# A change to a kernel

A Trainium2 kernel in raw Bass. Each change is traced through the code before it is run; then its result is given, and at the end why.

## The inputs

From the reference program:

~~~python
D_MODEL = 2048
BATCH = 1
SEQ = 256
DEPTH = 1
A_HEADS = 16
A_HEAD_DIM = 128
IDX_HEADS = 16
IDX_DIM = 64
INDEX_TOPK_MAX = 256
B_HEADS = 16
Q_LORA = 512
KV_LORA = 512
QK_NOPE = 128
QK_ROPE = 64
V_HEAD = 128
ROPE_THETA = 10000.0
D_FF = 5632
CONV_W = 3
PLE_DIM = 256
N_BRANCH = 2
Q_BLOCK = 128
DEEPNORM_ALPHA = (2.0 * DEPTH) ** 0.25
DEEPNORM_BETA = (8.0 * DEPTH) ** -0.25
LN_EPS = 1e-5
RMS_EPS = 1e-6
NEG = -1e30
SPLITS = (
    A_HEADS * A_HEAD_DIM,
    A_HEAD_DIM,
    A_HEAD_DIM,
    IDX_HEADS * IDX_DIM,
    IDX_DIM,
    IDX_HEADS,
    Q_LORA,
    KV_LORA,
    QK_ROPE,
    N_BRANCH * D_MODEL,
)
D_IN = sum(SPLITS)
kernel_name = "hybrid_dsa_mla_convffn_deepnorm_block"
_drawn_inputs = setup_inputs
def setup_inputs(seed: int = 0) -> dict:
    key = jax.random.key(seed)
    ks = jax.random.split(key, 24)
    f32 = jnp.float32
    nrm = lambda k, shape, fan_in, gain=1.0: jax.random.normal(k, shape, f32) * (gain * fan_in ** -0.5)
    L = DEPTH
    return {
        'x': jax.random.normal(ks[0], (BATCH, SEQ, D_MODEL), f32),
        'p': jax.random.normal(ks[1], (DEPTH, BATCH, SEQ, PLE_DIM), f32),
        'w_in': nrm(ks[2], (L, D_MODEL, D_IN), D_MODEL),
        'q_a_norm': 1.0 + 0.02 * jax.random.normal(ks[3], (L, Q_LORA), f32),
        'kv_a_norm': 1.0 + 0.02 * jax.random.normal(ks[4], (L, KV_LORA), f32),
        'w_uq': nrm(ks[5], (L, Q_LORA, B_HEADS, QK_NOPE + QK_ROPE), Q_LORA),
        'w_uk': nrm(ks[6], (L, KV_LORA, B_HEADS, QK_NOPE), KV_LORA),
        'w_uv': nrm(ks[7], (L, KV_LORA, B_HEADS, V_HEAD), KV_LORA),
        'w_branch_a': nrm(ks[8], (L, A_HEADS * A_HEAD_DIM, D_MODEL), A_HEADS * A_HEAD_DIM),
        'w_branch_b': nrm(ks[9], (L, B_HEADS * V_HEAD, D_MODEL), B_HEADS * V_HEAD),
        'w_o': nrm(ks[10], (L, D_MODEL, D_MODEL), D_MODEL, DEEPNORM_BETA),
        'ln1_g': 1.0 + 0.02 * jax.random.normal(ks[11], (L, D_MODEL), f32),
        'ln1_b': 0.02 * jax.random.normal(ks[12], (L, D_MODEL), f32),
        'w_up': nrm(ks[13], (L, D_MODEL, 2 * D_FF), D_MODEL),
        'conv_w': nrm(ks[14], (L, CONV_W, 2 * D_FF), CONV_W),
        'conv_b': 0.02 * jax.random.normal(ks[15], (L, 2 * D_FF), f32),
        'w_down': nrm(ks[16], (L, D_FF, D_MODEL), D_FF, DEEPNORM_BETA),
        'w_pg': nrm(ks[17], (L, D_MODEL, D_MODEL), D_MODEL),
        'b_pg': 0.02 * jax.random.normal(ks[18], (L, D_MODEL), f32),
        'w_pe': nrm(ks[19], (L, PLE_DIM, D_MODEL), PLE_DIM),
        'ln2_g': 1.0 + 0.02 * jax.random.normal(ks[20], (L, D_MODEL), f32),
        'ln2_b': 0.02 * jax.random.normal(ks[21], (L, D_MODEL), f32),
    }
def setup_inputs(seed=0):
    import zlib
    import numpy as np
    out = dict(_drawn_inputs(seed))
    spreads = {}
    factors = {'q_a_norm': 8.0,
     'kv_a_norm': 8.0,
     'ln1_g': 3.007,
     'ln1_b': 2.985,
     'conv_b': 7.559,
     'b_pg': 64.0,
     'ln2_g': 8.28,
     'ln2_b': 7.958}
    for name, (base, spread) in spreads.items():
        noise = np.random.default_rng([zlib.crc32(name.encode()), seed]).standard_normal(out[name].shape)
        drawn = base * np.exp(spread * noise) if base else spread * noise
        out[name] = __import__('jax').numpy.asarray(drawn.astype(out[name].dtype))
    for name, factor in factors.items():
        out[name] = (out[name] * factor).astype(out[name].dtype)
    return out
~~~

## The kernel

This version passes the check below. Parts that the changes do not touch are left out, as marked.

~~~python
from contextlib import ExitStack
import numpy as np
import concourse.bass as bass
from concourse import mybir
F32 = mybir.dt.float32
F32R = mybir.dt.float32r
ALU = mybir.AluOpType
ACT = mybir.ActivationFunctionType
AX_X = mybir.AxisListType.X
P = 128
S = 256
D = 2048
HEADS = 16
HD = 128
ROPE = 64
LORA = 512
TOPK = 64
FF = 5632
PLE = 256
ALPHA = 2.0 ** 0.25
LN_EPS = 1e-5
RMS_EPS = 1e-6
NEG = -1e30
# ... lines 24 to 26 left out
AHEAD = 3
BLK = 8
UNIT = BLK * P
DT = D // P
FT = FF // P
LT = LORA // P
N_FEAT = 20
T_KIDX, T_WIDX, T_KA, T_VA, T_QIDX, T_CQ, T_CKV = 0, 1, 2, 3, 4, 12, 16
SC = P + S
BLOCKS = ((0, 0, P), (1, P, S))
U_FEAT, U_QA, U_UQ, U_UK, U_UV = 2 * N_FEAT, 2 * DT, 12, 8, 8
U_GATE, U_BRANCH, U_PLE, U_O, U_PG, U_UP = 4 * DT, 4 * DT, 4, 2 * DT, 2 * DT, 4 * FT
U_DOWN_TILE = -(-FT // BLK)
# ... lines 40 to 48 left out
C_BPG = C_LN2B + DT
C_QN = C_BPG + DT
# ... lines 51 to 57 stand in the diff
LN_DVE, LN_POOL = (0, 1), (2, 3)
class Count:
    def __init__(self, start=0):
        self.base, self.k = start, 0
    @property
    def value(self):
        return self.base + self.k
    def add(self, n=1):
        self.k += n
def repeat(eng, times, body, *counts):
    starts = [c.value for c, _ in counts]
    with eng.Fori(0, times) as i:
        for (c, n), s in zip(counts, starts):
            c.base, c.k = i * n + s, 0
        body(i)
        assert all(c.k == n for c, n in counts), [(c.k, n) for c, n in counts]
    for (c, n), s in zip(counts, starts):
        c.base, c.k = s + times * n, 0
def hybrid_block(nc, stream, x_t, p_t, params, consts_stay, consts_early, masks, out):
    with ExitStack() as ctx:
        def sb(name, shape, dt=F32):
            return ctx.enter_context(nc.sbuf_tensor(name, shape, dt))
        def overlay(*items):
            with ExitStack() as phase:
                return [phase.enter_context(nc.sbuf_tensor(n, s, d)) for n, s, d in items]
# ... lines 83 to 87 left out
        par = sb("par", [P, N_PAR])
        kc = sb("kc", [P, K_STAY])
# ... lines 90 to 96 stand in the diff
            ("rel", [P, 2, SC], F32), ("qi_st", [P, S], F32), ("top8", [P, 2, 8], F32),
            ("cnt", [P, 2], F32), ("spare", [P, 1], F32))
        _, bias, prob, prob_t, qa_st, qn_st, qp_st, v_st, nmx, sm, rsm = overlay(
# ... lines 100 to 108 stand in the diff
            ("x_hl", [P, DT, 2 * S], F32R), ("qa", [P, DT, S], F32),
            ("qk", [P, 40, S], F32), ("v_mla", [P, 2, D], F32),
# ... lines 111 to 113 left out
        qp, qn, kn = (qk[:, a:b] for a, b in ((0, 8), (8, 24), (24, 40)))
        _, x_raw = overlay(gap("g2", 88), ("x_raw", [P, DT, S], F32))
        _, c_sq, c_std = overlay(gap("g2b", 88), ("c_sq", [P, 2, LT, S], F32), ("c_std", [P, 2, S], F32))
# ... lines 117 to 119 left out
        res, _, ple = overlay(("res", [P, DT, S], F32), gap("g5", 95), ("ple", [P, DT, S], F32))
# ... lines 121 to 124 left out
        bank = [ctx.enter_context(nc.psum_tensor(f"bank{i}", [P, 2 * S], F32)) for i in range(8)]
        def sem(name):
            return ctx.enter_context(nc.semaphore(name))
# ... lines 128 to 130 left out
        mm_done = sem("mm_done")
        half_done = sem("half_done")
        bank_free = sem("bank_free")
        par_in, kc_in, ke_in, caus_in, dist_in, p_in, res_in = (sem(n) for n in (
            "par_in", "kc_in", "ke_in", "caus_in", "dist_in", "p_in", "res_in"))
        x_in = [sem(f"x_in{c}") for c in range(4)]
        x_hi, x_lo = sem("x_hi"), sem("x_lo")
        pre_mm, pre_read = sem("pre_mm"), sem("pre_read")
        qi_staged, idx_mm, relu_done, idx_used = (sem(n) for n in (
            "qi_staged", "idx_mm", "relu_done", "idx_used"))
        rms_sq, rms_mm, rms_std, rms_n, rms_hi, rms_lo = (sem(n) for n in (
            "rms_sq", "rms_mm", "rms_std", "rms_n", "rms_hi", "rms_lo"))
        rot_mm, rot_read, rot_mul, rot_done = (sem(n) for n in (
            "rot_mm", "rot_read", "rot_mul", "rot_done"))
        q_staged, v_staged, sc_a, sc_b, nmx_ready, exp_done, prob_ready = (sem(n) for n in (
            "q_staged", "v_staged", "sc_a", "sc_b", "nmx_ready", "exp_done", "prob_ready"))
        tr_mm, pt_a, pt_b, pv_mm, o_out, gate_th = (sem(n) for n in (
# ... lines 148 to 158 stand in the diff
        def chunk(c):
            return res[:, 4 * c:4 * c + 4]
        def over_tiles(v):
            return v[:].rearrange("p (o s) -> p o s", o=1).to_broadcast([P, 4, S])
        block = ctx.enter_context(nc.Block())
# ... lines 164 to 170 stand in the diff
            sp.dma_start(ke[:], consts_early).then_inc(ke_in, 16)
            sp.dma_start(caus[:], masks[0]).then_inc(caus_in, 16)
            sp.dma_start(dist[:], masks[1]).then_inc(dist_in, 16)
# ... lines 174 to 191 left out
        def _(pe):
            U, T = Count(), Count()
# ... lines 194 to 197 left out
            def block_mm(s, c, b, x, first, last):
                w = slice(c * P, c * P + P)
                pe.matmul(bank[b][:], w_hi[:, s, w], x, start=first, stop=False)
                return pe.matmul(bank[b][:, S:2 * S], w_lo[:, s, w], x[:, 0:S], start=False, stop=last)
            def take_unit():
                pe.wait_ge(lo_done, U.value + 1)
            def take_bank(users=2):
                pe.wait_ge(bank_free, T.value + (3 - users))
            def unit_of_tile(s, b, x, k0, n=BLK, first=False, last=False, need=None):
# ... lines 207 to 209 left out
                for c in range(n):
                    if need:
                        need(k0 + c)
                    ins = block_mm(s, c, b, x[:, k0 + c], first and c == 0, last and c == n - 1)
                ins.then_inc(mm_done, 1)
                U.add()
                if last:
# ... lines 217 to 225 stand in the diff
            def each(sem_, n, start=0):
                def need(k):
# ... lines 228 to 230 left out
            STD = ((U, 4), (T, 2))
            x2 = (x_hl, x_hl)
            def tiles_split(sem_, start=0):
                def need(k):
# ... lines 235 to 241 stand in the diff
                        for t in range(per):
                            b = (s * per + t) % 4
                            take_bank(4)
                            for k in range(nk):
                                ins = block_mm(s, t * nk + k, b, x[:, k0 + k], k == 0, k == nk - 1)
# ... lines 247 to 252 stand in the diff
            pe.wait_ge(kc_in, 16)
            pe.wait_ge(ke_in, 16)
            pe.wait_ge(bank_free, 2 + 4)
# ... lines 256 to 261 left out
                      start=True, stop=True).then_inc(pre_mm, 1)
            J = Count()
# ... lines 264 to 292 stand in the diff
                    for tb in range(2):
                        o = bank[s % 2][:, tb * S:tb * S + S]
                        for k in range(LT):
# ... lines 296 to 299 left out
                            pe.matmul(o, c_hi, w_lo[:, s, w], start=False, stop=False)
                            ins = pe.matmul(o, c_lo, w_hi[:, s, w], start=False, stop=k == LT - 1)
# ... lines 302 to 314 stand in the diff
                    half_ = slice(ROPE * par_, ROPE * par_ + ROPE)
                    h = Hd.value
                    pe.wait_ge(q_staged, h + 1)
                    for q, c0, nk in BLOCKS:
                        ins = pe.matmul(bank[2][:, c0:c0 + nk], qa_st[:, q * P:q * P + P], ka_s[:, 0:nk],
# ... lines 320 to 340 left out
                    for m, v in enumerate((va, v_st)):
                        pe.matmul(bank[6 + par_][:, m * S:m * S + S], v[:, 0], prob_t[:, m, 0:S],
                                  start=True, stop=False)
                        ins = pe.matmul(bank[6 + par_][:, m * S + P:m * S + S], v[:, 1], prob_t[:, m, S:SC],
                                        start=False, stop=True)
                    ins.then_inc(pv_mm, 1)
                    Hd.add()
# ... lines 348 to 360 stand in the diff
            repeat(pe, FT, two_tiles((x1_hl, x1_hl)), *STD)
            def down(i):
                for s in range(2 * U_DOWN_TILE):
                    t, c = divmod(s, U_DOWN_TILE)
                    lastu = c == U_DOWN_TILE - 1
                    unit_of_tile(s % RING, t, act_hl, c * BLK, DOWN_LAST if lastu else BLK,
                                 first=c == 0, last=lastu, need=tiles_split(act_lo, 1) if t == 0 else None)
# ... lines 368 to 370 left out
        def _(act):
            U, T = Count(), Count()
# ... lines 373 to 379 left out
            def read_half(b, scale=1.0):
                act.wait_ge(mm_done, U.value + 1)
                act.wait_ge(bank_free, T.value + 1)
                act.activation(half[:, b % 2], bank[b][:, 0:S], ACT.Copy, scale=scale).then_inc(half_done, 1)
                T.add()
            def two_tiles(scale=1.0, before=None, after=None):
                def body(i):
# ... lines 387 to 408 stand in the diff
                               ).then_inc(x_hi, 1)
                if c < AHEAD:
                    act.wait_ge(loaded[c], 16)
                    act.activation(w_hi[:, c], raw[:, c], ACT.Copy).then_inc(hi_done, 1)
# ... lines 413 to 416 left out
            J = Count()
            def indexer(i):
                act.wait_ge(idx_mm, J.value + 2)
                for b in range(2):
# ... lines 421 to 456 stand in the diff
                    h = Hd.value
# ... lines 458 to 476 left out
                    act.activation(prob_t[:, 0], bank[4][:, 0:SC], ACT.Copy).then_inc(pt_a, 1)
                    read_half(1)
                    act.wait_ge(bank_free, T.value + 2)
                    act.activation(gate[:, i * 4 + 2 * par_ + 1], tmp[:, 1], ACT.Tanh, scale=0.5
# ... lines 481 to 522 stand in the diff
                    act.wait_ge(cv_done, 2 * J.value + 1)
                    act.wait_ge(cv_free, J.value + 1)
                    act.activation(th[:], cv[:, 0], ACT.Tanh, scale=0.5).then_inc(th_done, 1)
                    act.wait_ge(th_done, J.value + 1)
# ... lines 527 to 529 left out
            def down(final):
                def body(i):
                    n_s = 2 * U_DOWN_TILE
                    for s in range(n_s):
                        if not (final and s + AHEAD >= n_s):
                            split_hi_down(s)
                        U.add()
                        if s % U_DOWN_TILE == U_DOWN_TILE - 1:
                            read_half(s // U_DOWN_TILE)
                            squares(i, s // U_DOWN_TILE)
                return body
            def split_hi_down(s):
                n = DOWN_LAST if (s + AHEAD) % U_DOWN_TILE == U_DOWN_TILE - 1 else BLK
                v, turn = (s + AHEAD) % RING, (s + AHEAD) // RING
# ... lines 544 to 550 stand in the diff
        def _(dve):
            U, T, H, V = Count(), Count(), Count(), Count()
            dve.sem_inc(bank_free, 2)
            dve.sem_inc(idx_used, 2)
            dve.sem_inc(rot_done, 2)
            dve.sem_inc(o_out, 2)
            def step(ins):
                ins.then_inc(dve_step, 1)
                V.add()
            def steps_done():
                dve.wait_ge(dve_step, V.value)
            def sub(o, a, b):
                return dve.tensor_tensor(o, a, b, ALU.subtract)
            def stt(o, a, s, b, op0, op1):
                return dve.scalar_tensor_tensor(out=o, in0=a, scalar=s, in1=b, op0=op0, op1=op1)
# ... lines 566 to 571 left out
            def add_half(b, o, scale=1.0):
                dve.wait_ge(half_done, H.value + 1)
                stt(o, bank[b][:, S:2 * S], scale, half[:, b % 2], ALU.mult, ALU.add).then_inc(bank_free, 1)
                H.add()
                T.add()
            def tile_done():
                dve.wait_ge(bank_free, T.value + 2)
            def two_tiles(take, before=None):
                def body(i):
                    for s in range(4):
                        split_lo(s)
                        U.add()
                        if s % 2:
                            take(i, s // 2)
                return body
# ... lines 587 to 607 left out
            step(dve.tensor_tensor(kpe[:], kpe[:], tmp[:, 0], ALU.add))
            steps_done()
# ... lines 610 to 629 stand in the diff
                step(dve.reciprocal(c_std[:, n], c_std[:, n]))
                steps_done()
# ... lines 632 to 635 left out
            for n, t in enumerate((T_CQ, T_CKV)):
# ... lines 637 to 644 stand in the diff
            steps_done()
            step(dve.tensor_copy(work[:], score[:]))
            def topk_round():
                for q, c0, nk in BLOCKS:
                    steps_done()
                    dve.memset(spare[:], 0.0)
                    step(dve.max(top8[:, q], work[:, c0:c0 + nk]))
                    steps_done()
# ... lines 653 to 705 stand in the diff
                dve.wait_ge(gate_th, G.value + 1)
                add_half(b, tmp[:, b])
                G.add()
            G = Count()
# ... lines 710 to 764 left out
            def gated(i, b):
# ... lines 766 to 768 left out
                if b:
                    steps_done()
# ... lines 771 to 793 stand in the diff
                step(dve.reciprocal(rstd[:], rstd[:]))
                steps_done()
                dve.sem_inc(ln_rstd, 1)
# ... lines 797 to 816 left out
            def residual(i, b):
                add_half(b, tmp[:, b])
                tile_done()
                stt(res[:, i * 2 + b], res[:, i * 2 + b], ALPHA, tmp[:, b], ALU.mult, ALU.add).then_inc(res_tile, 1)
            repeat(dve, DT // 2, two_tiles(residual), *STD)
            norm(0, C_LN1G, C_LN1B)
# ... lines 823 to 840 stand in the diff
            steps_done()
# ... lines 842 to 854 left out
            def down(final):
                def body(i):
                    n_s = 2 * U_DOWN_TILE
                    for s in range(n_s):
                        if not (final and s + AHEAD >= n_s):
                            last = (s + AHEAD) % U_DOWN_TILE == U_DOWN_TILE - 1
                            split_lo(s, (DOWN_LAST if last else BLK) * P)
                        U.add()
                        if s % U_DOWN_TILE == U_DOWN_TILE - 1:
                            b = s // U_DOWN_TILE
                            t = i * 2 + b
                            add_half(b, tmp[:, b])
                            tile_done()
                            dve.tensor_tensor(res[:, t], res[:, t], tmp[:, b], ALU.add).then_inc(res_tile, 1)
                return body
# ... lines 870 to 873 left out
        def _(pool):
# ... lines 875 to 882 left out
            def step(ins):
                ins.then_inc(pool_step, 1)
                V.add()
            def steps_done():
                pool.wait_ge(pool_step, V.value)
            def rope(i):
                for s in range(4):
                    j = i * 4 + s
                    pool.wait_ge(rot_read, R.value + 1)
                    pool.tensor_tensor(tmp[:, s % 2], tmp[:, s % 2], ke[:, K_SIN:K_SIN + S], ALU.mult
                                       ).then_inc(rot_mul, 1)
# ... lines 894 to 900 stand in the diff
                for par_ in range(2):
# ... lines 902 to 906 left out
                    pool.wait_ge(pv_mm, i * 2 + (par_ + 1))
# ... lines 908 to 920 stand in the diff
            def norm(w):
                pool.wait_ge(ln_mean, w + 1)
                for c in LN_POOL:
                    step(pool.tensor_tensor(chunk(c), chunk(c), over_tiles(mean), ALU.subtract))
                steps_done()
                pool.wait_ge(ln_rstd, w + 1)
                for c in LN_POOL:
# ... lines 928 to 934 stand in the diff
            pool.sem_inc(act_lo, 1)
            def activate(j):
                pool.wait_ge(act_lo, J.value + 1)
# ... lines 938 to 946 left out
                pool.tensor_tensor(act_hl[:, j, S:2 * S], av[:], act_hl[:, j, 0:S].bitcast(F32), ALU.subtract
                                   ).then_inc(act_lo, 1)
# ... lines 949 to 955 stand in the diff
    q_a, k_a, v_a, q_idx, k_idx, w_idx, c_q, c_kv, k_pe, gates = (
# ... lines 957 to 973 left out
def constants():
# ... lines 975 to 989 left out
    dup_rot = np.zeros((P, P), np.float32)
# ... lines 991 to 997 stand in the diff
    import concourse.bacc as bacc
# ... lines 999 to 1005 left out
    down = np.zeros((DT, P, U_DOWN_TILE * BLK, P), w["w_down"].dtype)
    down[:, :, 0:FT] = w["w_down"].reshape(FT, P, DT, P).transpose(2, 1, 0, 3)
    down = down.reshape(DT, P, U_DOWN_TILE, UNIT).transpose(0, 2, 1, 3).reshape(-1, P, UNIT)
# ... lines 1009 to 1022 left out
    masks, stay, early = constants()
# ... lines 1024 to 1035 left out
~~~

## The check

Each version is built for the chip and then run in the instruction-level simulator with its race detector on. The run must end, and the outputs must be finite and agree with the reference within bounds. A version can fail by a data race, a semaphore race, a deadlock, NaN or inf, wrong values, a read of memory that it has not written, or a refusal by the build. The simulator fills memory that was never written with NaN and refuses most reads of bytes that still belong to an earlier tile.

## Change 1, to the kernel above

~~~diff
--- before.py
+++ after.py
@@ -51,7 +51,7 @@
 C_KVN = C_QN + LT
 C_EPS = C_KVN + LT
 N_PAR = C_EPS + 3
-K_IDENT, K_ONES = 0, P
+K_IDENT, K_MEAN = 0, P
 K_STAY = 2 * P
 K_COS, K_SIN, K_ROT, K_DUP, K_DUPROT = 0, S, 2 * S, 2 * S + P, 2 * S + 2 * P
 K_EARLY = 2 * S + 3 * P
@@ -90,7 +90,7 @@
         half = sb("half", [P, 2, S])
         tmp = sb("tmp", [P, 2, S])
         ident = kc[:, K_IDENT:K_IDENT + P]
-        ones = kc[:, K_ONES:K_ONES + P]
+        mean_of = kc[:, K_MEAN:K_MEAN + P]
         madd, dist, caus, ke, score, work, rel, qi_st, top8, cnt, spare = overlay(
             ("madd", [P, SC], F32), ("dist", [P, SC], F32), ("caus", [P, SC], F32),
             ("ke", [P, K_EARLY], F32), ("score", [P, SC], F32), ("work", [P, SC], F32),
@@ -100,9 +100,9 @@
             ("masks_", [P, 3 * SC], F32), ("bias", [P, SC], F32), ("prob", [P, 2, SC], F32),
             ("prob_t", [P, 2, SC], F32), ("qa_st", [P, S], F32), ("qn_st", [P, S], F32),
             ("qp_st", [P, S], F32), ("v_st", [P, 2, HD], F32), ("nmx", [P, 2, 2], F32), ("sm", [P, 4], F32), ("rsm", [P, 4], F32))
-        p_raw, p_hl, merged, sq, rows, mean, var, rstd = overlay(
+        p_raw, p_hl, merged, sq, rows, spare_, mean, var, rstd = overlay(
             ("p_raw", [P, 2, S], F32), ("p_hl", [P, 2, 2 * S], F32R), ("merged", [P, S], F32),
-            ("sq", [P, 2, S], F32), ("rows", [P, 2, S], F32), ("mean", [P, S], F32),
+            ("sq", [P, 2, S], F32), ("rows", [P, 2, S], F32), ("spare_", [P, 1], F32), ("mean", [P, S], F32),
             ("var", [P, S], F32), ("rstd", [P, S], F32))
         sb("scratch", [P, 16 * 256 + 128])
         x_hl, qa, qk, v_mla, ka_s, kpe, va, wix, _, feat, c_hl = overlay(
@@ -148,11 +148,11 @@
             "tr_mm", "pt_a", "pt_b", "pv_mm", "o_out", "gate_th"))
         o_hi, o_lo, m_lo, p_hi, p_lo = (sem(n) for n in ("o_hi", "o_lo", "m_lo", "p_hi", "p_lo"))
         row_added = [sem("row_added"), sem("square_added")]
-        res_tile, sq_done, ln_mm, ln_mean, ln_var, ln_std, ln_rstd, ln_pool, ln_aff, x1_hi, x1_lo = (
-            sem(n) for n in ("res_tile", "sq_done", "ln_mm", "ln_mean", "ln_var", "ln_std", "ln_rstd",
+        res_tile, sq_done, ln_mm, ln_msq, ln_mean, ln_var, ln_std, ln_rstd, ln_pool, ln_aff, x1_hi, x1_lo = (
+            sem(n) for n in ("res_tile", "sq_done", "ln_mm", "ln_msq", "ln_mean", "ln_var", "ln_std", "ln_rstd",
                              "ln_pool", "ln_aff", "x1_hi", "x1_lo"))
-        pg_sum, pg_th, cv_done, cv_free, th_done, sig_done, act_lo = (sem(n) for n in (
-            "pg_sum", "pg_th", "cv_done", "cv_free", "th_done", "sig_done", "act_lo"))
+        pg_th, pg_sig, cv_done, cv_free, th_done, sig_done, act_lo = (sem(n) for n in (
+            "pg_th", "pg_sig", "cv_done", "cv_free", "th_done", "sig_done", "act_lo"))
         pool_step = sem("pool_step")
         dve_step = sem("dve_step")
         out_done = sem("out_done")
@@ -164,7 +164,6 @@
         @block.sync
         def _(sp):
             for c in range(4):
-                sp.dma_start(x_raw[:, 4 * c:4 * c + 4], x_t[:, 4 * c:4 * c + 4]).then_inc(x_in[c], 16)
                 sp.dma_start(raw[:, c], stream[c]).then_inc(loaded[c], 16)
             sp.dma_start(par[:], params).then_inc(par_in, 16)
             sp.dma_start(kc[:], consts_stay).then_inc(kc_in, 16)
@@ -217,9 +216,9 @@
                     T.add()
             def two_tiles(xs, before=None, needs=(None, None)):
                 def body(i):
-                    if before:
-                        before(i)
                     for s in range(4):
+                        if before and s % 2 == 0:
+                            before(i)
                         unit_of_tile(s, s // 2, xs[s // 2], BLK * (s % 2), first=s % 2 == 0,
                                      last=s % 2 == 1, need=needs[s // 2])
                 return body
@@ -235,7 +234,7 @@
                     if k % 4 == 0:
                         pe.wait_ge(sem_, k + 4 + start)
                 return need
-            def tiles_of_unit(x, k0, nk, per):
+            def tiles_of_unit(x, k0, nk, per, after=None):
                 def body(i):
                     for s in range(4):
                         take_unit()
@@ -247,6 +246,8 @@
                             T.add()
                         ins.then_inc(mm_done, 1)
                         U.add()
+                        if after:
+                            after(i, s)
                 return body
             two_tiles(x2, needs=(each(x_lo, 4), None))(0)
             repeat(pe, N_FEAT // 2 - 1, two_tiles(x2), *STD)
@@ -264,29 +265,35 @@
             def indexer(i):
                 pe.wait_ge(qi_staged, J.value + 1)
                 pe.wait_ge(relu_done, 2 * J.value + 2)
-                for b in range(2):
-                    h = slice(ROPE * b, ROPE * b + ROPE)
-                    key = feat[h, T_KIDX if b == 0 else T_WIDX]
-                    for q, c0, nk in BLOCKS:
+                for q, c0, nk in BLOCKS:
+                    for b in range(2):
+                        h = slice(ROPE * b, ROPE * b + ROPE)
+                        key = feat[h, T_KIDX if b == 0 else T_WIDX]
                         ins = pe.matmul(bank[4 + b][:, c0:c0 + nk], qi_st[h, q * P:q * P + P],
                                         key[:, 0:nk], start=True, stop=True)
                 ins.then_inc(idx_mm, 1)
                 J.add()
             pe.wait_ge(bank_free, 2 + 12)
-            repeat(pe, 4, two_tiles(x2, indexer), *STD, (J, 1))
+            repeat(pe, 4, two_tiles(x2, indexer), *STD, (J, 2))
             pe.wait_ge(pre_read, 1)
             for n in range(2):
                 pe.wait_ge(rms_sq, n + 1)
                 for t in range(LT):
-                    ins = pe.matmul(bank[6 + n][:, 0:S], ones, c_sq[:, n, t], start=t == 0, stop=t == LT - 1)
+                    ins = pe.matmul(bank[6 + n][:, 0:S], mean_of, c_sq[:, n, t], start=t == 0, stop=t == LT - 1)
                 ins.then_inc(rms_mm, 1)
-            repeat(pe, 4, two_tiles(x2, indexer), *STD, (J, 1))
+            repeat(pe, 4, two_tiles(x2), *STD)
             pe.wait_ge(bank_free, T.value + 2)
             pe.wait_ge(rms_lo, 1)
             repeat(pe, U_UQ // 4, tiles_of_unit(c_hl, 0, LT, 2), (U, 4), (T, 8))
             pe.wait_ge(rms_lo, 2)
-            repeat(pe, U_UK // 4, tiles_of_unit(c_hl, LT, LT, 2), (U, 4), (T, 8))
-            def values_and_rope(i):
+            J = Count()
+            def rotate(i, s):
+                pe.wait_ge(rot_done, J.value + 1)
+                pe.matmul(bank[4 + s % 2][:, 0:S], ke[:, K_ROT:K_ROT + P],
+                          qp[:, i * 4 + s], start=True, stop=True).then_inc(rot_mm, 1)
+                J.add()
+            repeat(pe, U_UK // 4, tiles_of_unit(c_hl, LT, LT, 2, rotate), (U, 4), (T, 8), (J, 4))
+            def values(i):
                 for s in range(4):
                     take_unit()
                     take_bank()
@@ -302,13 +309,7 @@
                     ins.then_inc(mm_done, 1)
                     U.add()
                     T.add()
-                    pe.wait_ge(rot_done, J.value + 1)
-                    pe.matmul(bank[4 + s % 2][:, 0:S], ke[:, K_ROT:K_ROT + P],
-                              qp[:, i * 4 + s], start=True, stop=True).then_inc(rot_mm, 1)
-                    J.add()
-            J = Count()
-            pe.wait_ge(bank_free, T.value + 2)
-            repeat(pe, U_UV // 4, values_and_rope, (U, 4), (T, 4), (J, 4))
+            repeat(pe, U_UV // 4, values, (U, 4), (T, 4))
             Hd = Count()
             def heads(i):
                 for par_ in range(2):
@@ -348,13 +349,25 @@
             pe.wait_ge(pre_read, 2)
             repeat(pe, HEADS // 2, heads, (U, 8), (T, 4), (Hd, 2))
             repeat(pe, DT, two_tiles((oa_hl, ob_hl), needs=(each(o_lo, 4), each(o_lo, 4, 4))), *STD)
-            pe.wait_ge(bank_free, T.value + 2)
             pe.wait_ge(p_lo, 1)
-            tiles_of_unit(p_hl, 0, 2, 4)(0)
+            for s in range(4):
+                take_unit()
+                if s == 1:
+                    pe.wait_ge(bank_free, T.value - 4 + 2)
+                for t in range(4):
+                    if s > 1:
+                        take_bank(8)
+                    for k in range(2):
+                        ins = block_mm(s, t * 2 + k, (4 + 4 * s + t) % 8, p_hl[:, k], k == 0, k == 1)
+                    T.add()
+                ins.then_inc(mm_done, 1)
+                U.add()
             def norm_sums(w):
-                for n in range(2):
-                    pe.wait_ge(row_added[n], DT * (w + 1) + 2)
-                    pe.matmul(bank[6 + n][:, 0:S], ones, rows[:, n], start=True, stop=True).then_inc(ln_mm, 1)
+                for n, (done, last) in enumerate(((res_tile, res[:, DT - 1]), (sq_done, sq[:, 1]))):
+                    pe.wait_ge(row_added[n], (DT - 1) * (w + 1) + 2)
+                    pe.matmul(bank[6 + n][:, 0:S], mean_of, rows[:, n], start=True, stop=False)
+                    pe.wait_ge(done, DT * (w + 1))
+                    pe.matmul(bank[6 + n][:, 0:S], mean_of, last, start=False, stop=True).then_inc(ln_mm, 1)
             repeat(pe, DT // 2, two_tiles((m_hl, m_hl), needs=(tiles_split(m_lo), None)), *STD)
             norm_sums(0)
             repeat(pe, DT // 2, two_tiles((x1_hl, x1_hl), needs=(each(x1_lo, 4), None)), *STD)
@@ -387,22 +400,26 @@
                     for s in range(4):
                         split_hi(s)
                         U.add()
-                        if s == 1 and before:
+                        if s % 2 and before:
                             before(i)
                         if s % 2:
                             read_half(s // 2, scale)
                             if after:
                                 after(i, s // 2)
                 return body
-            def tiles_of_unit(per):
+            def tiles_of_unit(per, banks=4, b0=0, after=None):
                 def body(i):
                     for s in range(4):
                         split_hi(s)
                         U.add()
                         for t in range(per):
-                            read_half((s * per + t) % 4)
+                            read_half((b0 + s * per + t) % banks)
+                        if after:
+                            after(s)
                 return body
             STD = ((U, 4), (T, 2))
+            for c in range(4):
+                act.dma_start(x_raw[:, 4 * c:4 * c + 4], x_t[:, 4 * c:4 * c + 4]).then_inc(x_in[c], 16)
             for c in range(4):
                 act.wait_ge(x_in[c], 16)
                 act.activation(x_hl[:, 4 * c:4 * c + 4, 0:S], x_raw[:, 4 * c:4 * c + 4], ACT.Copy
@@ -421,36 +438,38 @@
                     act.wait_ge(idx_used, 2 * J.value + 1 + b)
                     act.activation(rel[:, b], bank[4 + b][:, 0:SC], ACT.Relu).then_inc(relu_done, 1)
                 J.add()
-            repeat(act, 4, two_tiles(before=indexer), *STD, (J, 1))
+            repeat(act, 4, two_tiles(before=indexer), *STD, (J, 2))
             act.wait_ge(par_in, 16)
             for n in range(2):
                 act.wait_ge(rms_mm, n + 1)
                 k = SCALE_B ** 2 if n == 0 else 1.0
                 e = C_EPS + (2 if n == 0 else 1)
-                act.activation(c_std[:, n], bank[6 + n][:, 0:S], ACT.Sqrt, scale=1.0 / (LORA * k),
+                act.activation(c_std[:, n], bank[6 + n][:, 0:S], ACT.Sqrt, scale=D / (LORA * k),
                                bias=par[:, e:e + 1]).then_inc(rms_std, 1)
             for n, t in enumerate((T_CQ, T_CKV)):
                 act.wait_ge(rms_n, LT * (n + 1))
                 act.activation(c_hl[:, LT * n:LT * n + LT, 0:S], feat[:, t:t + LT], ACT.Copy
                                ).then_inc(rms_hi, 1)
-            repeat(act, 4, two_tiles(before=indexer), *STD, (J, 1))
-            repeat(act, (U_UQ + U_UK) // 4, tiles_of_unit(2), (U, 4), (T, 8))
+            repeat(act, 4, two_tiles(), *STD)
+            R = Count()
+            def read_rotation(s):
+                act.wait_ge(rot_mm, R.value + 1)
+                act.wait_ge(rot_done, R.value + 1)
+                act.activation(tmp[:, s % 2], bank[4 + s % 2][:, 0:S], ACT.Copy).then_inc(rot_read, 1)
+                R.add()
+            repeat(act, U_UQ // 4, tiles_of_unit(2), (U, 4), (T, 8))
+            repeat(act, U_UK // 4, tiles_of_unit(2, after=read_rotation), (U, 4), (T, 8), (R, 4))
             def values(i):
                 for s in range(4):
                     split_hi(s)
                     U.add()
-                    act.wait_ge(rot_mm, R.value + 1)
-                    act.wait_ge(rot_done, R.value + 1)
-                    act.activation(tmp[:, s % 2], bank[4 + s % 2][:, 0:S], ACT.Copy).then_inc(rot_read, 1)
-                    R.add()
                     act.wait_ge(mm_done, U.value + 1)
                     act.activation(v_mla[:, :, bass.ds(i * (4 * S) + s * S, S)],
                                    bank[s % 2][:].rearrange("p (b n) -> p b n", b=2), ACT.Copy
                                    ).then_inc(bank_free, 1)
                     T.add()
-            R = Count()
             act.wait_ge(bank_free, T.value + 2)
-            repeat(act, U_UV // 4, values, (U, 4), (T, 4), (R, 4))
+            repeat(act, U_UV // 4, values, (U, 4), (T, 4))
             Hd = Count()
             def heads(i):
                 for par_ in range(2):
@@ -481,42 +500,48 @@
                                    ).then_inc(gate_th, 1)
                     Hd.add()
             repeat(act, HEADS // 2, heads, (U, 8), (T, 4), (Hd, 2))
+            act.wait_ge(pv_mm, HEADS + 1)
+            act.dma_start(p_raw[:], p_t).then_inc(p_in, 16)
             act.wait_ge(mm_done, U.value + 1)
             act.wait_ge(o_out, HEADS + 2)
             for src, dst in ((qa, oa_hl), (qn, ob_hl)):
                 for c in range(4):
                     act.activation(dst[:, 4 * c:4 * c + 4, 0:S], src[:, 4 * c:4 * c + 4], ACT.Copy
                                    ).then_inc(o_hi, 1)
-            act.wait_ge(pv_mm, HEADS + 1)
-            act.dma_start(p_raw[:], p_t).then_inc(p_in, 16)
+            act.wait_ge(p_in, 16)
+            act.activation(p_hl[:, :, 0:S], p_raw[:], ACT.Copy).then_inc(p_hi, 1)
             repeat(act, DT, two_tiles(0.5), *STD)
             act.dma_start(res[:], x_t).then_inc(res_in, 16)
-            act.wait_ge(p_in, 16)
-            act.activation(p_hl[:, :, 0:S], p_raw[:], ACT.Copy).then_inc(p_hi, 1)
-            tiles_of_unit(4)(0)
-            N = Count()
+            tiles_of_unit(4, 8, 4)(0)
+            N, A = Count(), Count()
             def squares(i, b):
                 act.wait_ge(res_tile, N.value + 1)
-                act.wait_ge(row_added[1], N.value + 1)
+                act.wait_ge(row_added[1], A.value + 1)
+                A.add()
                 act.activation(sq[:, b], res[:, i * 2 + b], ACT.Square).then_inc(sq_done, 1)
                 N.add()
             def norm(w):
+                act.activation(spare_[:], par[:, C_EPS:C_EPS + 1], ACT.Sqrt)
                 act.wait_ge(ln_mm, 2 * w + 1)
-                act.activation(mean[:], bank[6][:, 0:S], ACT.Copy, scale=1.0 / D).then_inc(ln_mean, 1)
+                act.activation(var[:], bank[6][:, 0:S], ACT.Square).then_inc(ln_msq, 1)
                 act.wait_ge(ln_var, w + 1)
                 act.activation(rstd[:], rstd[:], ACT.Sqrt, bias=par[:, C_EPS:C_EPS + 1]).then_inc(ln_std, 1)
-            repeat(act, DT // 2, two_tiles(after=squares), *STD, (N, 2))
+            repeat(act, DT // 2, two_tiles(after=squares), *STD, (N, 2), (A, 2))
             norm(0)
+            A.base = A.base - 1
             for c in range(4):
                 act.wait_ge(ln_aff, c + 1)
                 t = slice(4 * c, 4 * c + 4)
                 act.activation(x1_hl[:, t, 0:S], res[:, t], ACT.Copy).then_inc(x1_hi, 1)
             G = Count()
-            def pg_tanh(i, b):
-                act.wait_ge(pg_sum, G.value + 1)
-                act.activation(tmp[:, b], tmp[:, b], ACT.Tanh, scale=0.5).then_inc(pg_th, 1)
+            def pg_sigmoid(i, b):
+                act.wait_ge(bank_free, T.value + 2)
+                act.activation(tmp[:, b], tmp[:, b], ACT.Tanh, scale=0.5,
+                               bias=par[:, bass.ds(i * 2 + (C_BPG + b), 1)]).then_inc(pg_th, 1)
+                act.wait_ge(pg_th, G.value + 1)
+                act.activation(tmp[:, b], tmp[:, b], ACT.Copy, scale=0.5, bias=0.5).then_inc(pg_sig, 1)
                 G.add()
-            repeat(act, DT // 2, two_tiles(after=pg_tanh), *STD, (G, 2))
+            repeat(act, DT // 2, two_tiles(after=pg_sigmoid), *STD, (G, 2))
             J = Count()
             def silu_tanh(i, b):
                 if b == 1:
@@ -544,7 +569,7 @@
                 act.wait_ge(loaded[v], (U.value - s) * (16 // RING) + 16 * (turn + 1))
                 act.wait_ge(mm_done, U.value + 1)
                 act.activation(w_hi[:, v, 0:n * P], raw[:, v, 0:n * P], ACT.Copy).then_inc(hi_done, 1)
-            repeat(act, DT // 2 - 1, down(False), (U, 2 * U_DOWN_TILE), (T, 2), (N, 2))
+            repeat(act, DT // 2 - 1, down(False), (U, 2 * U_DOWN_TILE), (T, 2), (N, 2), (A, 2))
             down(True)(DT // 2 - 1)
             norm(1)
         @block.vector
@@ -610,20 +635,17 @@
             dve.sem_inc(pre_read, 1)
             J = Count()
             def q_and_indexer(i, b):
-                add_half(b, qa[:, i * 2 + b + qa0[0]])
-                if b == 0:
-                    return
-                for b in range(2):
-                    dve.wait_ge(relu_done, 2 * J.value + 3 + b)
-                    dve.wait_ge(idx_used, 2 * J.value + 2 + b)
+                add_half(b, qa[:, i * 2 + b])
+                for e in range(2):
+                    dve.wait_ge(relu_done, 2 * J.value + 3 + e)
+                    dve.wait_ge(idx_used, 2 * J.value + 2 + e)
                     for q, c0, nk in BLOCKS:
-                        ins = stt(score[:, c0:c0 + nk], rel[:, b, c0:c0 + nk],
-                                  wix[:, q, bass.ds(i * 2 + (qa0[0] + b), 1)],
+                        ins = stt(score[:, c0:c0 + nk], rel[:, e, c0:c0 + nk],
+                                  wix[:, q, bass.ds(i * 4 + (2 * b + e), 1)],
                                   score[:, c0:c0 + nk], ALU.mult, ALU.add)
                     ins.then_inc(idx_used, 1)
                 J.add()
-            qa0 = [0]
-            repeat(dve, 4, two_tiles(q_and_indexer), *STD, (J, 1))
+            repeat(dve, 4, two_tiles(q_and_indexer), *STD, (J, 2))
             dve.wait_ge(par_in, 16)
             for n, t in enumerate((T_CQ, T_CKV)):
                 dve.wait_ge(rms_std, n + 1)
@@ -637,8 +659,7 @@
                 dve.wait_ge(rms_hi, n + 1)
                 k = slice(LT * n, LT * n + LT)
                 sub(c_hl[:, k, S:2 * S], feat[:, t:t + LT], f32(c_hl[:, k, 0:S])).then_inc(rms_lo, 1)
-            qa0 = [8]
-            repeat(dve, 4, two_tiles(q_and_indexer), *STD, (J, 1))
+            step(dve.tensor_scalar(par[:, C_BPG:C_BPG + DT], par[:, C_BPG:C_BPG + DT], 0.5, None, ALU.mult))
             dve.wait_ge(caus_in, 16)
             dve.wait_ge(idx_used, 2 + HEADS)
             step(dve.tensor_tensor(score[:], score[:], caus[:], ALU.add))
@@ -653,53 +674,56 @@
                     dve.memset(spare[:], 0.0)
                     step(dve.match_replace(out=work[:, c0:c0 + nk], in_to_replace=top8[:, q],
                                            in_values=work[:, c0:c0 + nk], imm_value=-3e38))
-            def latent_tiles(base, rounds_at):
+            def q_and_topk(i, b):
+                add_half(b, qa[:, i * 2 + (DT // 2 + b)])
+                topk_round()
+            repeat(dve, 4, two_tiles(q_and_topk), *STD, (V, 8))
+            steps_done()
+            gt, eq = rel[:, 0], rel[:, 1]
+            for q, c0, nk in BLOCKS:
+                c = slice(c0, c0 + nk)
+                step(dve.tensor_scalar(gt[:, c], score[:, c], top8[:, q, 7:8], None, ALU.is_gt))
+                step(dve.tensor_scalar(eq[:, c], score[:, c], top8[:, q, 7:8], None, ALU.is_equal))
+            steps_done()
+            for q, c0, nk in BLOCKS:
+                c = slice(c0, c0 + nk)
+                step(dve.tensor_reduce(cnt[:, q:q + 1], gt[:, c], AX_X, ALU.add))
+                step(dve.tensor_tensor_scan(work[:, c], eq[:, c], eq[:, c], 0.0, ALU.add, ALU.max))
+            steps_done()
+            step(dve.tensor_scalar(cnt[:], cnt[:], -1.0, float(TOPK), ALU.mult, ALU.add))
+            steps_done()
+            for q, c0, nk in BLOCKS:
+                c = slice(c0, c0 + nk)
+                step(stt(work[:, c], work[:, c], cnt[:, q:q + 1], eq[:, c], ALU.is_le, ALU.mult))
+            steps_done()
+            step(dve.tensor_tensor(work[:], work[:], gt, ALU.add))
+            steps_done()
+            step(dve.tensor_scalar(work[:], work[:], -1.0, -NEG, ALU.add, ALU.mult))
+            steps_done()
+            step(dve.tensor_tensor(madd[:], work[:], caus[:], ALU.add))
+            steps_done()
+            R = Count()
+            def latent_tiles(base, rope):
                 def body(i):
                     for s in range(4):
                         split_lo(s)
                         U.add()
                         for t in range(2):
                             add_half((2 * s + t) % 4, qk[:, i * 8 + (base + 2 * s + t)])
-                        if s in rounds_at:
-                            topk_round()
+                        if rope:
+                            j = i * 4 + s
+                            dve.wait_ge(rot_mul, 2 * R.value + 2)
+                            dve.tensor_tensor(qp[:, j], qp[:, j], tmp[:, s % 2], ALU.add).then_inc(rot_done, 1)
+                            R.add()
                 return body
-            repeat(dve, U_UQ // 4, latent_tiles(0, (0, 2)), (U, 4), (T, 8), (H, 8), (V, 8))
-            repeat(dve, U_UK // 4, latent_tiles(24, (1,)), (U, 4), (T, 8), (H, 8), (V, 4))
-            steps_done()
-            gt, eq = rel[:, 0], rel[:, 1]
-            for q, c0, nk in BLOCKS:
-                c = slice(c0, c0 + nk)
-                step(dve.tensor_scalar(gt[:, c], score[:, c], top8[:, q, 7:8], None, ALU.is_gt))
-                step(dve.tensor_scalar(eq[:, c], score[:, c], top8[:, q, 7:8], None, ALU.is_equal))
-            steps_done()
-            for q, c0, nk in BLOCKS:
-                c = slice(c0, c0 + nk)
-                step(dve.tensor_reduce(cnt[:, q:q + 1], gt[:, c], AX_X, ALU.add))
-                step(dve.tensor_tensor_scan(work[:, c], eq[:, c], eq[:, c], 0.0, ALU.add, ALU.max))
-            steps_done()
-            step(dve.tensor_scalar(cnt[:], cnt[:], -1.0, float(TOPK), ALU.mult, ALU.add))
-            steps_done()
-            for q, c0, nk in BLOCKS:
-                c = slice(c0, c0 + nk)
-                step(stt(work[:, c], work[:, c], cnt[:, q:q + 1], eq[:, c], ALU.is_le, ALU.mult))
-            steps_done()
-            step(dve.tensor_tensor(work[:], work[:], gt, ALU.add))
-            steps_done()
-            step(dve.tensor_scalar(work[:], work[:], -1.0, -NEG, ALU.add, ALU.mult))
-            steps_done()
-            step(dve.tensor_tensor(madd[:], work[:], caus[:], ALU.add))
-            steps_done()
+            repeat(dve, U_UQ // 4, latent_tiles(0, False), (U, 4), (T, 8), (H, 8))
+            repeat(dve, U_UK // 4, latent_tiles(24, True), (U, 4), (T, 8), (H, 8), (R, 4))
             def values(i):
                 for s in range(4):
                     split_lo(s)
                     U.add()
                     T.add()
-                    j = i * 4 + s
-                    dve.wait_ge(rot_mul, 2 * R.value + 2)
-                    dve.tensor_tensor(qp[:, j], qp[:, j], tmp[:, s % 2], ALU.add).then_inc(rot_done, 1)
-                    R.add()
-            R = Count()
-            repeat(dve, U_UV // 4, values, (U, 4), (T, 4), (R, 4))
+            repeat(dve, U_UV // 4, values, (U, 4), (T, 4))
             Hd = Count()
             dve.wait_ge(dist_in, 16)
             def gate_tile(b):
@@ -771,23 +795,24 @@
                     step(dve.tensor_tensor(merged[:], tmp[:, 0], tmp[:, 1], ALU.add))
                     steps_done()
                     split_tile(m_hl, i, merged[:], m_lo)
-            repeat(dve, DT, two_tiles(gated), *STD, (V, 4))
             dve.wait_ge(p_hi, 1)
             sub(p_hl[:, :, S:2 * S], p_raw[:], f32(p_hl[:, :, 0:S])).then_inc(p_lo, 1)
+            repeat(dve, DT, two_tiles(gated), *STD, (V, 4))
             for s in range(4):
                 split_lo(s)
                 U.add()
                 for t in range(4):
-                    add_half(t, ple[:, 4 * s + t])
+                    add_half((4 + 4 * s + t) % 8, ple[:, 4 * s + t])
             dve.wait_ge(m_lo, DT)
             def norm(w, c_g, c_b):
-                dve.wait_ge(ln_mean, w + 1)
-                step(dve.tensor_tensor(var[:], mean[:], mean[:], ALU.mult))
-                steps_done()
+                dve.wait_ge(ln_mm, 2 * w + 1)
+                dve.tensor_copy(mean[:], bank[6][:, 0:S]).then_inc(ln_mean, 1)
+                dve.wait_ge(ln_msq, w + 1)
                 dve.wait_ge(ln_mm, 2 * w + 2)
-                step(stt(var[:], bank[7][:, 0:S], 1.0 / D, var[:], ALU.mult, ALU.subtract))
+                step(dve.tensor_tensor(var[:], bank[7][:, 0:S], var[:], ALU.subtract))
                 steps_done()
                 dve.tensor_scalar(rstd[:], var[:], 0.0, None, ALU.max).then_inc(ln_var, 1)
+                dve.wait_ge(ln_mean, w + 1)
                 for c in LN_DVE:
                     step(sub(chunk(c), chunk(c), over_tiles(mean)))
                 dve.wait_ge(ln_std, w + 1)
@@ -823,18 +848,18 @@
             G = Count()
             def embed(i, b):
                 add_half(b, tmp[:, b])
-                tile_done()
-                t = i * 2 + b
-                dve.tensor_scalar(tmp[:, b], tmp[:, b], par[:, bass.ds(i * 2 + (C_BPG + b), 1)], None, ALU.add
-                                  ).then_inc(pg_sum, 1)
-                G.add()
-                dve.wait_ge(pg_th, G.value)
-                step(dve.tensor_scalar(tmp[:, b], tmp[:, b], 0.5, 0.5, ALU.mult, ALU.add))
-                steps_done()
-                step(dve.tensor_tensor(tmp[:, b], tmp[:, b], ple[:, t], ALU.mult))
-                steps_done()
-                step(stt(res[:, t], res[:, t], ALPHA, tmp[:, b], ALU.mult, ALU.add))
-            repeat(dve, DT // 2, two_tiles(embed), *STD, (G, 2), (V, 6))
+                if b == 0:
+                    return
+                for b in range(2):
+                    t = i * 2 + b
+                    dve.wait_ge(pg_sig, G.value + 1)
+                    G.add()
+                    step(dve.tensor_tensor(tmp[:, b], tmp[:, b], ple[:, t], ALU.mult))
+                for b in range(2):
+                    t = i * 2 + b
+                    steps_done()
+                    step(stt(res[:, t], res[:, t], ALPHA, tmp[:, b], ALU.mult, ALU.add))
+            repeat(dve, DT // 2, two_tiles(embed), *STD, (G, 2), (V, 4))
             steps_done()
             J = Count()
             step(dve.memset(u[:, :, 0:2], 0.0))
@@ -894,7 +919,7 @@
                     pool.tensor_tensor(qp[:, j], qp[:, j], ke[:, K_COS:K_COS + S], ALU.mult
                                        ).then_inc(rot_mul, 1)
                     R.add()
-            repeat(pool, U_UV // 4, rope, (R, 4))
+            repeat(pool, U_UK // 4, rope, (R, 4))
             pool.wait_ge(rot_done, 2 + 8)
             pool.wait_ge(bank_free, 2 + N_FEAT + DT + 40 + U_UV)
             with pool.Fori(0, HEADS // 2) as i:
@@ -908,13 +933,20 @@
                     pool.tensor_copy(v_st[:], v_mla[:, :, bass.ds(i * (2 * HD) + par_ * HD, HD)]
                                      ).then_inc(v_staged, 1)
             A = Count()
-            def add_rows(i):
-                for b in range(2):
-                    for n, (done, new) in enumerate(((res_tile, res[:, i * 2 + b]), (sq_done, sq[:, b]))):
-                        pool.wait_ge(row_added[n], A.value + 2)
-                        pool.wait_ge(done, A.value + 1)
-                        pool.tensor_tensor(rows[:, n], rows[:, n], new, ALU.add).then_inc(row_added[n], 1)
-                    A.add()
+            def add_row(t, b):
+                for n, (done, new) in enumerate(((res_tile, res[:, t]), (sq_done, sq[:, b]))):
+                    pool.wait_ge(row_added[n], A.value + 2)
+                    pool.wait_ge(done, A.value + 1 + W[0])
+                    pool.tensor_tensor(rows[:, n], rows[:, n], new, ALU.add).then_inc(row_added[n], 1)
+                A.add()
+            def add_rows(w):
+                def body(i):
+                    for b in range(2):
+                        add_row(i * 2 + b, b)
+                W[0] = w
+                repeat(pool, DT // 2 - 1, body, (A, 2))
+                add_row(DT - 2, 0)
+            W = [0]
             def clear_rows():
                 step(pool.memset(rows[:], 0.0))
                 steps_done()
@@ -928,7 +960,7 @@
                     pool.tensor_tensor(chunk(c), chunk(c), over_tiles(rstd), ALU.mult).then_inc(ln_pool, 1)
             pool.wait_ge(m_lo, DT)
             clear_rows()
-            repeat(pool, DT // 2, add_rows, (A, 2))
+            add_rows(0)
             norm(0)
             J = Count()
             pool.sem_inc(cv_free, 1)
@@ -949,7 +981,7 @@
                 J.add()
             repeat(pool, FT, activate, (J, 1), (V, 3))
             clear_rows()
-            repeat(pool, DT // 2, add_rows, (A, 2))
+            add_rows(1)
             norm(1)
 def feature_tiles(w_in):
     at = np.cumsum([0, HEADS * HD, HD, HD, HEADS * ROPE, ROPE, HEADS, LORA, LORA, ROPE, 2 * D])
@@ -991,7 +1023,7 @@
     for i in range(P):
         dup[ROPE + i % ROPE, i] = 1.0
         dup_rot[ROPE:, i] = rot[i // ROPE * ROPE:i // ROPE * ROPE + ROPE, i]
-    stay = np.concatenate([np.eye(P, dtype=np.float32), np.ones((P, P), np.float32)], axis=1)
+    stay = np.concatenate([np.eye(P, dtype=np.float32), np.full((P, P), 1.0 / D, np.float32)], axis=1)
     early = np.concatenate([cos, sin, rot, dup, dup_rot], axis=1)
     return masks, stay, early
 def kernel(**inputs):
~~~

### Trace

**Step 1, the hunks.**
- `ones` becomes `mean_of`, filled with 1/D.
- `spare_` [P,1] is added before `mean`.
- Semaphores `ln_msq` and `pg_sig` are new; `pg_sum` goes.
- The x loads move from the SP queue to the ACT queue.
- `before` runs once per tile, so the indexer runs twice per trip with J step 2, in four trips.
- Rotation moves from the values loop into the UK loop (PE, ACT, DVE, Pool; `rot_*`, banks 4/5, `tmp`).
- The top-k rounds move into the second q loop.
- The p load moves ahead of the `o_hi` copies, and `p_hi` and `p_lo` move before the gate loop; the PLE tiles use eight banks.
- Norm: the last tile goes straight to PE, Pool adds 15 rows, the mean is copied by DVE, and its square is taken by ACT. Banks 6/7, `rows`, `sq`, `res`, `ln_mean`.
- The b_pg bias is halved in `par`; the sigmoid runs on ACT.

**Step 2, indexer.** The index is `i * 4 + (2 * b + e)`. Trip 0 gives 0..3 and trip 3 gives 12..15, which is all 16 heads. J rises by 2 in PE, ACT and DVE, and repeat expects 2. `relu_done` is awaited at 2J+3+e on DVE, and PE waits 2J+2 before reusing banks 4/5. The wait for `idx_used` at 2+16 before the mask add still fits. The staging code of `qi_st` is left out.

**Step 3, RMS scale.** The matmul gives sum/2048 and the scale is D/(LORA·k), so the value is sum/(512k), as before.

**Step 4, top-k.** One round makes 2 steps for each of 2 blocks, so 4; two calls per trip give V 8, which matches. Four trips give 8 rounds of 8 values, 64 in all. `rel` is reused as `gt`/`eq` after the last indexer reads, which the same DVE stream made. The target `qa[i*2+(8+b)]` covers 8..15.

**Step 5, rotation.** Is `qp` ready at the first `rotate`? UQ trip 0 wrote qp 0..7. PE's `take_bank(4)` waits in UK demand those tiles freed. Banks 4/5 were last read by Relu, which precedes the DVE tiles that PE awaited. ACT waits `rot_done` R+1: R=0 and R=1 use the initial 2, and R=7 needs 8, six done rotations, so tmp slot 1 is free. DVE's wait is `rot_mul` 2R+2, with two increments per rotation from Pool. PE issues the rotation after its unit and ACT reads it after both halves, so no cycle forms.

**Step 6, values banks.** PE lost its full wait. At the first value tile `take_bank()` needs tile T-2 freed; bank 0 was last tile T-4 and bank 1 T-3. ACT keeps `bank_free` T+2 before it increments that semaphore itself, so DVE's and ACT's increments do not mix.

**Step 7, p and PLE.** Does the early p load overwrite live bytes? p_raw covers bytes 0..2047 and p_hl 2048..6143 of the overlay, over the masks and `bias`. The last PV product (`pv_mm` 17) comes after all uses of those in head 15, and ACT waits for it first. The PLE banks are 4..7, 0..3, 4..7, 0..3 for PE, ACT and DVE alike. At s=1 PE waits T0+2, so every gate tile is freed. From s=2, `take_bank(8)` waits T-5, which is T-7 tiles freed, so tile T-8 is out. That is the tile that held the same bank.

**Step 8, sigmoid.** Tanh(0.5x + 0.5b) uses the halved `par`. The halving is followed by `steps_done` long before. ACT's `bank_free` T+2 after `T.add()` means this tile's `add_half` is done. pg_th and pg_sig are awaited at G+1. DVE makes 4 steps per trip, matching V 4. In-place reads of `tmp` are each fenced.

**Step 9, row counts.** Pool's first wait is `row_added` A+2 with A=0, so 2 are there at the start. Norm 0 makes 15 adds, giving 17, and PE waits 15+2. Norm 1 starts at A=15 with W=1 and waits `done` 17; the last has A=29, waits 31, and the total is 32, which PE awaits. ACT's A goes 16 to 15; tile 2 of norm 1 waits 18, the first tile's add. The counts agree.

**Step 10, the last tile's square.** Who orders ACT's read of `res[:, 15]` before Pool's in-place subtraction? Pool's `norm` waits only `ln_mean >= w + 1`, then writes chunks 2 and 3; chunk 3 is tiles 12..15. Before, `ln_mean` came from ACT, after its squares. Now it comes from DVE's `tensor_copy(mean, bank[6])`, behind `ln_mm >= 2 * w + 1` only.

That first `ln_mm` increment follows `row_added[0]` and `res_tile` 16, not `sq_done`, which PE awaits afterwards for n=1. Pool's own last `sq_done` wait is 15, from `add_row(DT - 2, 0)`, so it covers tile 14. DVE's knowledge of ACT ends at tile 15's `half_done`, which ACT posts before the square. No chain holds Square of tile 15 before Pool's write of chunk 3. In time the Pool write comes later as a rule, yet nothing enforces it.

**Step 11, bank 6.** ACT does `activation(var[:], bank[6][:, 0:S], ACT.Square)` after `ln_mm >= 2w+1`, and DVE does `tensor_copy(mean[:], bank[6][:, 0:S])` after the same value. Neither waits for the other; both touch all quadrants of bank 6. The Trainium skill's PSUM page says two engines on one bank and quadrant at once collide, reads against reads included, and that colliding reads return wrong data. The two start on the same increment, so they are likely to overlap, apart from ACT's possible delay behind its square and dummy Sqrt. Before, ACT alone read bank 6.

**Step 12, rest of norm.** DVE's `var` read waits for `ln_msq`; `mean` is awaited through `ln_mean` before its subtraction, and by then `ln_mm` 2w+2 covers all squares for DVE's own chunks. `spare_` is 4 bytes in an overlay whose tensors sum to 14,340 bytes, below the 16,432 that those of its sibling sum to.

**Step 13, weighing.** Arithmetic and counts hold in every phase traced. Two unordered pairs remain in the first norm: bank 6 read by ACT and DVE on one signal, and tile 15 of `res` read by ACT while Pool may write it. Both are data races on every schedule in the happens-before sense. The forecast is that the race detector stops the version in the first layer norm.

Verdict before the run: it fails with a data race (chance of passing: 8 in 100).

### Result

The version failed with a data race.

~~~text
PsumBankConflict: PSUM bank conflict (core 0): Activation READ(bank6) and the earlier DVE READ(bank6) both use PSUM bank 6, partitions 0-31, and nothing orders them: the earlier instruction is DVE instruction #899 and engine Activation is only synchronized with DVE instructions through #898.
Prior Instruction I-4201 : DVE TensorCopy wait:S[ln_mm]>=1 out=[dt.float32@mean_set:[[256, 128], [1, 256]]] in=[dt.float32@bank6_set:[[512, 128], [1, 256]]]  update:S[ln_mean]++1
Current Instruction I-2824 : ACT Activation wait:S[ln_mm]>=1 out=[dt.float32@var_set:[[256, 128], [1, 256]]] in=[dt.float32@bank6_set:[[512, 128], [1, 256]], 0, 1, 0] func=ActivationFunctionType.Square  update:S[ln_msq]++1
~~~

## Trying a fix

Step 11 found it: Activation's Square (I-2824) and DVE #899 (I-4201) both read bank 6 after `ln_mm` 1, with Activation synchronized only through #898. Copying `mean` after `ln_msq` orders them. It also puts ACT's last tile square before `ln_mean`, mending step 10.

~~~diff
--- before.py
+++ after.py
@@ -807,6 +807,6 @@
             def norm(w, c_g, c_b):
                 dve.wait_ge(ln_mm, 2 * w + 1)
+                dve.wait_ge(ln_msq, w + 1)
                 dve.tensor_copy(mean[:], bank[6][:, 0:S]).then_inc(ln_mean, 1)
-                dve.wait_ge(ln_msq, w + 1)
                 dve.wait_ge(ln_mm, 2 * w + 2)
                 step(dve.tensor_tensor(var[:], bank[7][:, 0:S], var[:], ALU.subtract))
~~~

ACT's bank 6 read completes before DVE's copy, and Pool's `ln_mean` wait then reaches back past ACT's square of tile 15. ACT's Square needs only PE's first `ln_mm`, so no waiting cycle forms; counts and space are unchanged. The remaining risk is a second fault in the final norm, the residual loops or left-out lines, since the run stopped in the first norm. The traced counts there agree, so a pass is likely. Chance of passing: 85 in 100.

The patched version passed the check.

The pass confirms that bank 6 is read in order and that no further race is reported; the patched version was not run on a chip. It does not prove that step 10's pair was a fault, since no run reported it, though the printed waits now order it. The patch cures the fault: the overlap of the two reads that it rules out was the collision itself. Pool's subtraction now also waits for ACT's square, and DVE still makes the mean.

## Why change 1 failed

The deciding rule is the PSUM page's: two engines may not access one bank and quadrant at once, reads against reads included. The older kernel was safe because ACT alone read bank 6, and DVE squared `mean` from SBUF.

A chip would be exposed too. The Trainium skill's PSUM page measured ScalarE-read with VectorE-read on one bank and quadrant as raising the collision error on 20/20 executes when the streams overlapped, mostly with wrong data. Here one increment satisfies both waits and nothing keeps the reads apart, though ACT may reach its read late, behind its last square and the dummy Sqrt; how often they would overlap was not measured.

The trace in hindsight. The forecast was right, and step 11 decided it. Recounted: 14,340 and 16,432 bytes, `row_added` 17 and 32, ACT's A going 16 to 15, `take_bank(8)` at T-5, and V 8 and V 4 all hold. The second fault, step 10's unordered square of `res[:, 15]` against Pool's subtraction, was not reported, since the run stopped at bank 6. That version's pass supports the closures of steps 2 to 9 in the simulator. Steps 2, 7 and 9 leaned on left-out lines, among them starting semaphore values.

To carry over. When a change gives an access of a PSUM bank to another engine, check that it is ordered against every access that a different engine still makes to the same bank and quadrant, since two reads also collide. When it moves a semaphore's increment to another engine, list what the old engine's program order had guaranteed to each waiter.
